# A change to a kernel

A Trainium2 kernel in Tile for eight cores. Each change is traced through the code before it is run; then its result is given, and at the end why.

## The inputs

From the reference program:

~~~python
D_MODEL = 1024
BATCH = 1
SEQ = 256
DEPTH = 1
CHUNK = 64
N_META = 16
POOL_WIDTH = 512
POOL_WINDOWS = (2, 4, 8, 16)
POOL_GROUPS = len(POOL_WINDOWS)
POOL_GROUP_DIM = POOL_WIDTH // POOL_GROUPS
POOL_OUT_DIM = D_MODEL // POOL_GROUPS
CONV_WIDTH = 512
CONV_KERNEL = 31
N_BRANCHES = 2
IN_COLS = POOL_WIDTH + 2 * CONV_WIDTH + N_BRANCHES * D_MODEL
N_EXPERTS = 32
TOP_K = 4
D_EXPERT = D_MODEL
SWIGLU_LIMIT = 7.0
SWIGLU_ALPHA = 1.702
MOE_BLOCK = 256
RMS_EPS = 1e-5
LN_EPS = 1e-5
kernel_name = "hybrid_pool_conformerconv_moe_block"
_drawn_inputs = setup_float32
def setup_float32(seed: int = 0) -> dict:
    key = jax.random.key(0)
    ks = jax.random.split(key, 24)
    f32 = jnp.float32
    n = lambda k, s, sc: jax.random.normal(k, s, f32) * sc
    L_ = DEPTH
    return {
        "x": n(ks[0], (BATCH, SEQ, D_MODEL), 1.0),
        "meta_tokens": n(ks[1], (N_META, D_MODEL), 1.0),
        "norm_mix_g": 1.0 + n(ks[2], (L_, D_MODEL), 0.05),
        "w_in": n(ks[3], (L_, D_MODEL, IN_COLS), D_MODEL ** -0.5),
        "b_in": n(ks[4], (L_, IN_COLS), 0.02),
        "w_pool_grp": n(ks[5], (L_, POOL_GROUPS, POOL_GROUP_DIM, POOL_OUT_DIM), POOL_GROUP_DIM ** -0.5),
        "pool_scale": 1.0 + n(ks[6], (L_, D_MODEL), 0.1),
        "w_dwconv": n(ks[7], (L_, CONV_KERNEL, CONV_WIDTH), CONV_KERNEL ** -0.5),
        "b_dwconv": n(ks[8], (L_, CONV_WIDTH), 0.02),
        "conv_ln_g": 1.0 + n(ks[9], (L_, CONV_WIDTH), 0.05),
        "conv_ln_b": n(ks[10], (L_, CONV_WIDTH), 0.02),
        "w_pw2": n(ks[11], (L_, CONV_WIDTH, D_MODEL), CONV_WIDTH ** -0.5),
        "b_pw2": n(ks[12], (L_, D_MODEL), 0.02),
        "w_out": n(ks[13], (L_, D_MODEL, D_MODEL), D_MODEL ** -0.5),
        "norm_ffn_g": 1.0 + n(ks[14], (L_, D_MODEL), 0.05),
        "router_w": n(ks[15], (L_, D_MODEL, N_EXPERTS), D_MODEL ** -0.5),
        "router_b": n(ks[16], (L_, N_EXPERTS), 0.01),
        "w_gate_up": n(ks[17], (L_, N_EXPERTS, D_MODEL, 2 * D_EXPERT), D_MODEL ** -0.5),
        "b_gate_up": n(ks[18], (L_, N_EXPERTS, 2 * D_EXPERT), 0.02),
        "w_down": n(ks[19], (L_, N_EXPERTS, D_EXPERT, D_MODEL), D_EXPERT ** -0.5),
        "b_down": n(ks[20], (L_, N_EXPERTS, D_MODEL), 0.02),
        "norm_final_g": 1.0 + n(ks[21], (D_MODEL,), 0.05),
    }
def setup_float32(seed=0):
    import zlib
    import numpy as np
    out = dict(_drawn_inputs(seed))
    spreads = {}
    factors = {'b_gate_up': 5.768, 'b_down': 6.568}
    for name, (base, spread) in spreads.items():
        noise = np.random.default_rng([zlib.crc32(name.encode()), seed]).standard_normal(out[name].shape)
        drawn = base * np.exp(spread * noise) if base else spread * noise
        out[name] = __import__('jax').numpy.asarray(drawn.astype(out[name].dtype))
    for name, factor in factors.items():
        out[name] = (out[name] * factor).astype(out[name].dtype)
    return out
def setup_inputs():
    return {k: jnp.asarray(v).astype(jnp.bfloat16) for k, v in setup_float32(0).items()}
~~~

## The kernel

This version passes the check below. Parts that the changes do not touch are left out, as marked.

~~~python
import concourse.bass as bass
from concourse import mybir
BF = mybir.dt.bfloat16
F32 = mybir.dt.float32
HF = mybir.dt.float16
ALU = mybir.AluOpType
ACT = mybir.ActivationFunctionType
AX = mybir.AxisListType
C8 = ("core_a", "core_b", "hbm")
RG = [list(range(8))]
D = 1024
NM = 16
L = 272
NE = 4
CAP = 64
EPS = 1e-5
def input_shard_spec():
    return {
# ... lines 19 to 22 left out
        "w_pw2": (None, None, C8),
        "b_pw2": (None, C8),
        "w_out": (None, C8, None),
        "w_gate_up": (None, C8, None, None),
        "b_gate_up": (None, C8, None),
        "w_down": (None, C8, None, None),
        "b_down": (None, C8, None),
    }
def kernel(tc, ins, outs):
    nc = tc.nc
    out = outs[0]
    pid = nc.partition_id()
    def sync_dep(later, earlier, why):
        tc.add_manual_dep(
# ... lines 37 to 42 stand in the diff
        wp = st.enter_context(tc.tile_pool(name="wp", bufs=2))
        wpc = st.enter_context(tc.tile_pool(name="wpc", bufs=1))
        est = contextlib.ExitStack()
        sb = est.enter_context(tc.tile_pool(name="sb", bufs=1))
        c_all = cst.tile([128, 8, 128], HF, name="c_all")
        recv1 = cst.tile([128, 2048], HF, name="recv1")
        hn_all = cst.tile([128, 8, 256], HF, name="hn_all")
        g_all = cst.tile([128, 2, 32], F32, name="g_all")
        recv2 = cst.tile([128, 2048], HF, name="recv2")
        o_all = cst.tile([128, 8, 256], BF, name="o_all")
        ones = cst.tile([128, 128], BF, name="ones")
        nc.vector.memset(ones[:], 1.0)
        ident = cst.tile([128, 128], BF, name="ident")
        nc.gpsimd.affine_select(ident[:], ones[:], pattern=[[-1, 128]], base=0, channel_multiplier=1,
                                compare_op=ALU.is_equal, fill=0.0)
        identh = cst.tile([128, 128], HF, name="identh")
        nc.vector.tensor_copy(identh[:], ident[:])
        tri = cst.tile([128, 128], BF, name="tri")
        nc.gpsimd.affine_select(tri[:], ones[:], pattern=[[1, 128]], base=0, channel_multiplier=-1,
                                compare_op=ALU.is_gt, fill=0.0)
# ... lines 63 to 78 stand in the diff
        wi = ins["w_in"][0].rearrange("(k p) n -> p k n", p=128)
        rows = sb.tile([64, 128], BF, name="rows")
        b5 = sb.tile([1, 512], BF, name="b5")
        grp = pid // 2
        nc.sync.dma_start(out=xt[0][:], in_=ins["x"][0, 0:128, :])
        nc.sync.dma_start(out=xt[1][:], in_=ins["x"][0, 128:256, :])
        nc.sync.dma_start(out=xm[:], in_=ins["meta_tokens"][:, :])
        nc.sync.dma_start(out=w_in[:, :, 128:192], in_=wi[:, :, bass.ds(512 + pid * 64, 64)])
        nc.sync.dma_start(out=w_in[:, :, 192:256], in_=wi[:, :, bass.ds(1024 + pid * 64, 64)])
        nc.sync.dma_start(out=w_in[:, :, 0:128], in_=wi[:, :, bass.ds(grp * 128, 128)])
        nc.sync.dma_start(out=w_in[:, :, 256:384], in_=wi[:, :, bass.ds(1536 + pid * 128, 128)])
        nc.sync.dma_start(out=w_in[:, :, 384:512], in_=wi[:, :, bass.ds(2560 + pid * 128, 128)])
        nc.vector.memset(rows[:], 0.0)
        nc.scalar.dma_start(out=rows[0:8, :], in_=ins["norm_mix_g"][0].rearrange("(r c) -> r c", c=128))
        nc.scalar.dma_start(out=rows[32:47, :], in_=ins["w_dwconv"][0, 0:30, :].rearrange("(r two) c -> r (two c)", two=2))
        nc.scalar.dma_start(out=rows[47:48, 0:64], in_=ins["w_dwconv"][0, 30:31, :])
        bi = ins["b_in"]
        nc.scalar.dma_start(out=b5[:, 128:256].rearrange("o (a c) -> o a c", a=2),
                            in_=bi[:, 512:1536].rearrange("o (a c) -> o a c", a=2)[:, :, bass.ds(pid * 64, 64)])
        nc.scalar.dma_start(out=b5[:, 0:128], in_=bi[:, bass.ds(grp * 128, 128)])
        nc.scalar.dma_start(out=b5[:, 256:512].rearrange("o (a c) -> o a c", a=2),
                            in_=bi[:, 1536:3584].rearrange("o (a c) -> o a c", a=2)[:, :, bass.ds(pid * 128, 128)])
        nc.gpsimd.dma_start(out=rows[16:17, :], in_=ins["pool_scale"][:, :])
        nc.gpsimd.dma_start(out=rows[17:18, :], in_=ins["b_pw2"][:, :])
        nc.gpsimd.dma_start(out=rows[24:28, :], in_=ins["conv_ln_g"][0].rearrange("(r c) -> r c", c=128))
        nc.gpsimd.dma_start(out=rows[28:32, :], in_=ins["conv_ln_b"][0].rearrange("(r c) -> r c", c=128))
        nc.gpsimd.dma_start(out=rows[8:16, :], in_=ins["norm_ffn_g"][0].rearrange("(r c) -> r c", c=128))
        bdw = sb.tile([1, 64], BF, name="bdw")
# ... lines 107 to 129 stand in the diff
        prev = []
        def load_gu(e, pool):
            g_l = []
            for k in range(8):
                t_ = pool.tile([128, 2048], BF, name=f"gu{k}", tag=f"gu{k}")
                g_l.append(t_)
                i_ = nc.sync.dma_start(out=t_[:], in_=wgu[0, e, k * 128:(k + 1) * 128, :])
                if len(prev) >= 3:
                    sync_dep(i_, prev[-3], "pace")
                prev.append(i_)
            gu_t.append(g_l)
# ... lines 141 to 150 stand in the diff
        for e in range(2):
# ... lines 152 to 163 stand in the diff
        for q in range(4):
            nc.vector.tensor_copy(m4[:, q * 32:(q + 1) * 32], id32[:])
        ident2 = cst.tile([128, 64], BF, name="ident2")
        nc.vector.tensor_tensor(ident2[:], ident[:, 0:64], ident[:, 64:128], op=ALU.add)
        ptab = cst.tile([128, 8, 4], F32, name="ptab")
        nc.vector.memset(ptab[:], 0.0)
        for g, w in enumerate((2, 4, 8, 16)):
            nc.vector.memset(ptab[:, 2 * g:2 * g + 2, g:g + 1], 1.0 / w)
# ... lines 172 to 179 stand in the diff
                    return pp.tile([128, n], dt, name="bank", tag="bank")
                pr_ps = bank(BF)
                nc.tensor.transpose(pr_ps[:, 0:64], rows[:], ident[0:64, 0:64])
                cols = cst.tile([128, 64], F32, name="cols")
# ... lines 184 to 199 stand in the diff
                nc.vector.memset(ss[:], 1.0)
                junk = sb.tile([128, D], BF, name="junk", tag="tA0")
                junk2 = sb.tile([128, D], BF, name="junk2", tag="tA1")
                nc.scalar.activation(junk[:], xt[0][:], ACT.Square, accum_out=ss[:, 0:1])
                nc.vector.scalar_tensor_tensor(out=junk2[:], in0=xt[1][:], scalar=1.0, in1=xt[1][:], op0=ALU.mult,
                                               op1=ALU.mult, accum_out=ss[:, 1:2])
                junk3 = sb.tile([NM, D], BF, name="junk3", tag="tC")
# ... lines 207 to 213 stand in the diff
                nc.vector.tensor_scalar(xsm[:], xm[:], rs[0:NM, 2:3], None, op0=ALU.mult)
                nc.vector.tensor_scalar(xs[1][:], xt[1][:], rs[:, 1:2], None, op0=ALU.mult)
                xT = sb.tile([128, 8, L], HF, name="xT", tag="tD")
                for k in range(8):
                    tp = bank(HF)
                    ks = slice(k * 128, (k + 1) * 128)
                    nc.tensor.transpose(tp[:, 0:NM], xsm[:, ks], identh[0:NM, 0:NM])
                    nc.tensor.transpose(tp[:, NM:NM + 128], xs[0][:, ks], identh[:])
                    nc.tensor.transpose(tp[:, NM + 128:L], xs[1][:, ks], identh[:])
                    if k % 2:
                        nc.scalar.activation(xT[:, k, :], tp[:, 0:L], ACT.Copy, scale=g_mix(k))
                    else:
                        nc.vector.tensor_scalar(xT[:, k, :], tp[:, 0:L], g_mix(k), None, op0=ALU.mult)
                def proj(c0, t0):
                    ps = bank()
                    nc.tensor.matmul(ps[:, 0:L - t0], b5[:, c0:c0 + 128], onel[:, t0:L], start=True, stop=False)
                    for k in range(8):
                        nc.tensor.matmul(ps[:, 0:L - t0], w_in[:, k, c0:c0 + 128], xT[:, k, t0:L],
# ... lines 232 to 234 left out
                a2 = sb.tile([128, 288], HF, name="a2")
                nc.vector.memset(a2[:], 0.0)
                sg = sb.tile([128, L], F32, name="sg", tag="sg")
                nc.scalar.activation(sg[0:64, :], ps_vg[64:128, 0:L], ACT.Sigmoid)
                nc.vector.tensor_tensor(a2[0:64, 14:14 + L], ps_vg[0:64, 0:L], sg[0:64, :], op=ALU.mult)
                nc.scalar.copy(a2[64:128, 13:13 + L], a2[0:64, 14:14 + L])
                ps_u = proj(0, 0)
                c_ps = bank()
                for t in range(2):
                    o_ = c_ps[:, t * 64:(t + 1) * 64]
                    nc.tensor.matmul(o_, ones[0:1, :], bdw[:], start=True, stop=False)
                    for pr in range(16):
                        k0 = 2 * pr + t * 128
                        nc.tensor.matmul(o_, a2[:, k0:k0 + 128], wdiag[:, pr, :], start=False, stop=pr == 15)
                c_sb = sb.tile([128, 128], HF, name="c_sb")
# ... lines 250 to 255 stand in the diff
                sgb = sb.tile([128, 256], F32, name="sgb")
                nc.scalar.activation(sga[:], ps_ga[:, 0:256], ACT.Sigmoid)
                nc.scalar.activation(sgb[:], ps_gb[:, 0:256], ACT.Sigmoid)
                u = sb.tile([128, L], F32, name="u", tag="u")
                nc.vector.tensor_copy(u[:], ps_u[:, 0:L])
                win = [u]
                for i, w in enumerate((1, 2, 4, 8)):
                    s_ = sb.tile([128, L], F32, name=f"win{i}", tag="win", bufs=3)
                    lo = 2 * w - 1
                    nc.vector.tensor_tensor(s_[:, lo:L], win[-1][:, lo:L], win[-1][:, lo - w:L - w], op=ALU.add)
                    win.append(s_)
                dacc = u
                for g in range(4):
                    n_ = sb.tile([128, 256], HF if g == 3 else F32, name=f"dacc{g}", tag="dacc", bufs=2)
                    nc.vector.scalar_tensor_tensor(out=n_[:], in0=win[g + 1][:, NM:L], scalar=pcoef[:, g:g + 1],
                                                   in1=u[:, NM:L] if g == 0 else dacc[:], op0=ALU.mult,
                                                   op1=ALU.subtract if g == 0 else ALU.add)
                    dacc = n_
                ya_ps = bank()
                nc.tensor.matmul(ya_ps[:, 0:256], w_pool[:], dacc[:], start=True, stop=True)
                m1 = sb.tile([128, 256], F32, name="m1")
                nc.vector.scalar_tensor_tensor(out=m1[:], in0=ya_ps[:, 0:256], scalar=cols[:, 16:17], in1=sga[:],
                                               op0=ALU.mult, op1=ALU.mult)
                st6 = sb.tile([128, 2, 6], F32, name="st6")
                mv = sb.tile([128, 2, 2], F32, name="mv")
                cn = sb.tile([128, 2, 512], HF, name="cn", tag="tA0")
                lrs = sb.tile([128, 2], F32, name="lrs")
                cview = c_all[:].rearrange("p r (t c) -> p t r c", t=2)
                ccop = sb.tile([128, 2, 512], HF, name="ccop", tag="tA1")
# ... lines 285 to 290 left out
                for t in range(2):
                    nc.vector.tensor_scalar(cn[:, t, :], ccop[:, t, :], mv[:, t, 0:1], lrs[:, t:t + 1],
                                            op0=ALU.subtract, op1=ALU.mult)
                sl = sb.tile([128, 4, 256], HF, name="sl", tag="tC")
                yb_ps = bank()
                for k in range(4):
                    tp = bank(HF)
                    for t in range(2):
                        nc.tensor.transpose(tp[:, t * 128:(t + 1) * 128], cn[:, t, k * 128:(k + 1) * 128], identh[:])
                    nc.scalar.activation(sl[:, k, :], tp[:, 0:256], ACT.Silu, scale=cols[:, 24 + k:25 + k],
                                         bias=cols[:, 28 + k:29 + k])
                    nc.tensor.matmul(yb_ps[:, 0:256], w_pw2[:, k, :], sl[:, k, :], start=k == 0, stop=k == 3)
                m2 = sb.tile([128, 256], F32, name="m2", tag="sg")
                nc.vector.scalar_tensor_tensor(out=m2[:], in0=yb_ps[:, 0:256], scalar=cols[:, 17:18], in1=sgb[:],
                                               op0=ALU.add, op1=ALU.mult)
                mixed = sb.tile([128, 256], HF, name="mixed")
                nc.vector.tensor_tensor(mixed[:], m1[:], m2[:], op=ALU.add)
                part1 = sb.tile([128, 2048], HF, name="part1", tag="tD")
                for t in range(2):
                    for h in range(2):
                        ps = bank()
                        nc.tensor.matmul(ps[:], mixed[:, t * 128:(t + 1) * 128], w_out[:, h * 512:(h + 1) * 512],
                                         start=True, stop=True)
                        o_ = part1[:, t * 1024 + h * 512:t * 1024 + (h + 1) * 512]
                        if h:
                            nc.scalar.copy(o_, ps[:])
                        else:
                            nc.vector.tensor_copy(o_, ps[:])
                inc = cc.remote_dma_broadcast_einops(recv1[:], part1[:], remote_sem=s_r1,
                                                     rearrange="R (S j) f -> S (R j) f")
                cc.wait_inc(s_r1, inc, acquire=[recv1[:]])
# ... lines 322 to 339 stand in the diff
                hjunk = sb.tile([128, 256], BF, name="hjunk")
                nc.scalar.activation(hjunk[:], hq_ps[:, 0:256], ACT.Square, accum_out=ssq[:])
                hgT = sb.tile([128, 8, 32], F32, name="hgT", tag="u")
                nc.vector.tensor_tensor(hgT[:], hT_ps[:, 0:256].rearrange("p (k t) -> p k t", k=8),
                                        cols[:, 8:16].unsqueeze(2).to_broadcast([128, 8, 32]), op=ALU.mult)
                sm_ps = bank()
                nc.tensor.matmul(sm_ps[:, 0:1], m4[:], ssq[:], start=True, stop=True)
                hrs = sb.tile([128, 1], F32, name="hrs")
                nc.vector.tensor_scalar(hrs[:], sm_ps[:, 0:1], 1.0 / D, EPS, op0=ALU.mult, op1=ALU.add)
                nc.gpsimd.tensor_tensor(hrs[:], hrs[:], nhalf[:, 0:1], op=ALU.pow)
                hnq = sb.tile([128, 256], HF, name="hnq")
                nc.vector.tensor_scalar(hnq[:], hq[:], hrs[:], None, op0=ALU.mult)
                inc = cc.remote_dma_broadcast_einops(hn_all[:], hnq[:], remote_sem=s_hn,
                                                     repeat="R (i j) f -> S (R j) i f", sizes={"j": 16})
                cc.wait_inc(s_hn, inc, acquire=[hn_all[:]])
                lg_ps = bank()
                rb_ps = bank()
                nc.tensor.matmul(rb_ps[0:32, 0:32], ones[0:1, 0:32], rb[:], start=True, stop=True)
                rbb = sb.tile([32, 32], F32, name="rbb")
                nc.vector.tensor_copy(rbb[:], rb_ps[0:32, 0:32])
                for k in range(8):
                    nc.tensor.matmul(lg_ps[0:32, 0:32], hgT[:, k, :], rw32[:, k, :], start=k == 0, stop=k == 7)
                lg = sb.tile([32, 32], F32, name="lg")
                nc.vector.scalar_tensor_tensor(out=lg[:], in0=lg_ps[0:32, 0:32], scalar=hrs[0:32, :], in1=rbb[:],
                                               op0=ALU.mult, op1=ALU.add)
# ... lines 365 to 367 left out
                nc.vector.tensor_scalar(nm[:], m8[:, 0:1], -1.0, None, op0=ALU.mult)
                ex = sb.tile([32, 32], F32, name="ex")
                nc.scalar.activation(ex[:], lg[:], ACT.Exp, bias=nm[:])
                exm = sb.tile([32, 32], F32, name="exm")
                es = sb.tile([32, 1], F32, name="es")
                nc.vector.scalar_tensor_tensor(out=exm[:], in0=lg[:], scalar=m8[:, 3:4], in1=ex[:], op0=ALU.is_ge,
                                               op1=ALU.mult, accum_out=es[:])
                nc.vector.reciprocal(es[:], es[:])
                gt = sb.tile([32, 32], F32, name="gt")
                nc.vector.tensor_scalar(gt[:], exm[:], es[:], None, op0=ALU.mult)
                inc = cc.remote_dma_broadcast_einops(g_all[:], gt[:], remote_sem=s_g,
                                                     repeat="R (t j) e -> S (R j) t e", sizes={"j": 16})
                cc.wait_inc(s_g, inc, acquire=[g_all[:]])
            est.close()
            wp3 = st.enter_context(tc.tile_pool(name="wp3", bufs=1, reuse_waits="tile"))
            lt = st.enter_context(tc.tile_pool(name="lt", bufs=1, reuse_waits="tile"))
# ... lines 384 to 390 stand in the diff
                g4 = lt.tile([128, 2, 4], F32, name="g4")
                nc.vector.tensor_copy(g4[:], g_all[:, :, bass.ds(pid * 4, 4)])
                g4b = lt.tile([128, 2, 4], BF, name="g4b")
                nc.vector.tensor_copy(g4b[:], g4[:])
                mk = lt.tile([128, 2, 4], BF, name="mk")
                nc.vector.tensor_scalar(mk[:], g4[:], 0.0, None, op0=ALU.is_gt)
                rk_ps = bank()
                nc.tensor.matmul(rk_ps[:, 0:4], tri[:], mk[:, 0, :], start=True, stop=True)
                nc.tensor.matmul(rk_ps[:, 4:8], tri[:], mk[:, 1, :], start=True, stop=False)
                nc.tensor.matmul(rk_ps[:, 4:8], ones[:], mk[:, 0, :], start=False, stop=True)
                pos = lt.tile([128, 8], F32, name="pos")
                nc.vector.scalar_tensor_tensor(out=pos[:], in0=rk_ps[:, 0:8], scalar=1.0,
                                               in1=mk[:].rearrange("p t e -> p (t e)"), op0=ALU.add, op1=ALU.mult)
                S = lt.tile([128, 8, CAP], HF, name="S")
                nc.vector.tensor_tensor(S[:], iota1[:].unsqueeze(1).to_broadcast([128, 8, CAP]),
                                        pos[:].unsqueeze(2).to_broadcast([128, 8, CAP]), op=ALU.is_equal)
                xg = lt.tile([128, 8, NE * CAP], HF, name="xg")
                for k in range(8):
                    ps = bank()
                    for t in range(2):
                        q, f = (k // 2), (k % 2) * 128
                        nc.tensor.matmul(ps[:, 0:256], hn_all[:, q * 2 + t, f:f + 128],
                                         S[:, t * 4:(t + 1) * 4, :].rearrange("p e s -> p (e s)"),
                                         start=t == 0, stop=t == 1)
                    if k % 2:
                        nc.scalar.activation(xg[:, k, :], ps[:, 0:256], ACT.Copy, scale=g_ffn(k))
                    else:
                        nc.vector.tensor_scalar(xg[:, k, :], ps[:, 0:256], g_ffn(k), None, op0=ALU.mult)
                sgT = lt.tile([128, NE, 2, 128], HF, name="sgT")
                for t in range(2):
                    Sg = lt.tile([128, NE, 2, CAP], HF, name=f"Sg{t}")
                    nc.gpsimd.tensor_tensor(Sg[:, :, 0, :], S[:, t * 4:(t + 1) * 4, :],
                                            g4b[:, t, :].unsqueeze(2).to_broadcast([128, NE, CAP]), op=ALU.mult)
                    nc.gpsimd.tensor_copy(Sg[:, :, 1, :], Sg[:, :, 0, :])
                    ps = bank(HF)
                    for e in range(NE):
                        nc.tensor.transpose(ps[:, e * 128:(e + 1) * 128], Sg[:, e].rearrange("p a s -> p (a s)"), identh[:])
                    nc.vector.tensor_copy(sgT[:, :, t, :], ps[:, 0:512].rearrange("p (e n) -> p e n", e=NE))
                g4T = lt.tile([4, 2, 128], BF, name="g4T")
                ps = bank(BF)
                for t in range(2):
                    nc.tensor.transpose(ps[0:4, t * 128:(t + 1) * 128], g4b[:, t, :], ident[:])
                nc.vector.tensor_copy(g4T[:].rearrange("p t n -> p (t n)"), ps[0:4, 0:256])
                acc = [[pacc.tile([128, 512], F32, name=f"acc{t}{h}") for h in range(2)] for t in range(2)]
                for t in range(2):
                    for h in range(2):
                        nc.tensor.matmul(acc[t][h][:], g4T[:, t, :], bdn[:, h * 512:(h + 1) * 512], start=True, stop=False,
                                         skip_group_check=True)
                def gate_up(e):
                    pg, pu = bank(), bank()
                    for gi, ps in ((0, pg), (1, pu)):
# ... lines 442 to 447 stand in the diff
                                nc.tensor.matmul(ps[:, m * CAP:(m + 1) * CAP], gu_t[e][k][:, c0:c0 + 128],
                                                 xg[:, k, e * CAP:(e + 1) * CAP],
                                                 start=False, stop=k == 7, skip_group_check=True)
# ... lines 451 to 457 stand in the diff
                    nc.vector.tensor_tensor(gs[:], ga[:], sg_[:], op=ALU.mult)
# ... lines 459 to 465 stand in the diff
                        for h in range(2):
                            nc.tensor.matmul(py[h * 64:(h + 1) * 64, :], av[:, k, :],
                                             dn_t[e][k // 2][:, k % 2, h * 512:(h + 1) * 512],
                                             start=k == 0, stop=k == 7, tile_position=(0, h * 64), skip_group_check=True)
                    ysb = lt.tile([128, 512], HF, name="ysb", bufs=2)
                    nc.scalar.copy(ysb[:], py[:])
                    return ysb
                def combine(e, ysb):
# ... lines 474 to 520 stand in the diff
                cc.wait_inc(s_o, inc, acquire=[o_all[:]])
        ov = out[0].rearrange("(t p) (q f) -> p t q f", t=2, q=4)
        oa = o_all[:].rearrange("p (q t) f -> p t q f", t=2)
        nc.sync.dma_start(out=ov[:, 0], in_=oa[:, 0])
        nc.scalar.dma_start(out=ov[:, 1], in_=oa[:, 1])
~~~

## The check

Each version is built for the chip and then run in the instruction-level simulator with its race detector on. The run must end, and the outputs must be finite and agree with the reference within bounds. A version can fail by a data race, a semaphore race, a deadlock, NaN or inf, wrong values, a read of memory that it has not written, or a refusal by the build. The simulator fills memory that was never written with NaN and refuses most reads of bytes that still belong to an earlier tile. Tile gives a tile its slot at its first write; tiles of one tag take their slots in the order in which the code first writes them, while other ready work may be reordered; a deadlock over slots is found when the kernel is built.

## Change 1, to the kernel above

~~~diff
--- before.py
+++ after.py
@@ -37,6 +37,11 @@
             later.ins, earlier.ins.name,
             mybir.DependencyInfo(mybir.DependencyClass.Sync, mybir.DependencyReason.DATA),
             reason=why)
+    def after(later, earlier):
+        tc.add_manual_dep(
+            later.ins, earlier.ins.name,
+            mybir.DependencyInfo(mybir.DependencyClass.NoSync, mybir.DependencyReason.DATA),
+            reason="issue order")
     import contextlib
     with contextlib.ExitStack() as st:
         cst = st.enter_context(tc.tile_pool(name="cst", bufs=1))
@@ -63,16 +68,12 @@
         iota1 = cst.tile([128, CAP], F32, name="iota1")
         nc.gpsimd.iota(iota1[:], pattern=[[1, CAP]], base=1, channel_multiplier=0,
                        allow_small_or_imprecise_dtypes=True)
-        onesw = cst.tile([8, 8, 64], BF, name="onesw")
-        nc.vector.memset(onesw[:], 1.0)
-        e8 = cst.tile([8, 8, 64], BF, name="e8")
-        nc.gpsimd.affine_select(e8[:], onesw[:], pattern=[[-1, 8], [0, 64]], base=0, channel_multiplier=1,
-                                compare_op=ALU.is_equal, fill=0.0)
-        q4 = cst.tile([4, 4, 32], BF, name="q4")
-        nc.gpsimd.affine_select(q4[:], onesw[0:4, 0:4, 0:32], pattern=[[-1, 4], [0, 32]], base=0,
-                                channel_multiplier=1, compare_op=ALU.is_equal, fill=0.0)
         nhalf = cst.tile([128, 4], F32, name="nhalf")
         nc.vector.memset(nhalf[:], -0.5)
+        eps1 = cst.tile([128, 1], F32, name="eps1")
+        nc.vector.memset(eps1[:], EPS)
+        warm = cst.tile([128, 4], F32, name="warm")
+        nc.scalar.activation(warm[:], nhalf[:], ACT.Sigmoid)
         xt = [sb.tile([128, D], BF, name=f"x{i}") for i in range(2)]
         xm = sb.tile([NM, D], BF, name="xm")
         w_in = sb.tile([128, 8, 512], BF, name="w_in")
@@ -107,23 +108,6 @@
         nc.gpsimd.dma_start(out=bdw[:], in_=ins["b_dwconv"][:, :])
         w_pool = sb.tile([128, 128], BF, name="w_pool")
         nc.gpsimd.dma_start(out=w_pool[:], in_=ins["w_pool_grp"][0, 0])
-        w_pw2 = sb.tile([128, 4, 128], BF, name="w_pw2")
-        nc.gpsimd.dma_start(out=w_pw2[:], in_=ins["w_pw2"][0].rearrange("(k p) n -> p k n", p=128))
-        w_out = sb.tile([128, D], BF, name="w_out")
-        nc.gpsimd.dma_start(out=w_out[:], in_=ins["w_out"][0])
-        xown = sb.tile([32, D], BF, name="xown")
-        xv = ins["x"][0].rearrange("(t q) d -> t q d", t=2)
-        nc.gpsimd.dma_start(out=xown[:], in_=xv[:, bass.ds(pid * 16, 16), :])
-        rw = sb.tile([128, 8, 32], BF, name="rw")
-        nc.gpsimd.dma_start(out=rw[:], in_=ins["router_w"][0].rearrange("(k p) n -> p k n", p=128))
-        rb = sb.tile([1, 32], BF, name="rb")
-        nc.gpsimd.dma_start(out=rb[:], in_=ins["router_b"][:, :])
-        bgu = cst.tile([8, NE, 2, 128], BF, name="bgu")
-        nc.gpsimd.dma_start(out=bgu[:], in_=ins["b_gate_up"][0].rearrange("e (g m p) -> m e g p", g=2, p=128))
-        bdn = cst.tile([NE, D], BF, name="bdn")
-        nc.gpsimd.dma_start(out=bdn[:], in_=ins["b_down"][0])
-        gfin = sb.tile([4, 256], BF, name="gfin")
-        nc.gpsimd.dma_start(out=gfin[:], in_=ins["norm_final_g"].rearrange("(q f) -> q f", q=4))
         wgu = ins["w_gate_up"]
         wdn = ins["w_down"]
         gu_t, dn_t = [], []
@@ -141,10 +125,15 @@
         def load_dn(e, pool):
             d_l = []
             for k in range(4):
-                t_ = pool.tile([128, 2, 1024], BF, name=f"dn{k}", tag=f"dn{k}")
+                t_ = pool.tile([128, 2048], BF, name=f"dn{k}", tag=f"dn{k}")
+                if e < NE - 1:
+                    src = wdn[0, e, k * 256:(k + 1) * 256, :].rearrange("(a p) n -> p a n", p=128)
+                    t_ = t_[:].rearrange("p (a n) -> p a n", a=2)
+                else:
+                    src = wdn[0, e, :, k * 256:(k + 1) * 256].rearrange("(a p) n -> p a n", p=128)
+                    t_ = t_[:].rearrange("p (a n) -> p a n", a=8)
                 d_l.append(t_)
-                i_ = nc.sync.dma_start(
-                    out=t_[:], in_=wdn[0, e, k * 256:(k + 1) * 256, :].rearrange("(a p) n -> p a n", p=128))
+                i_ = nc.sync.dma_start(out=t_, in_=src)
                 sync_dep(i_, prev[-3], "pace")
                 prev.append(i_)
             dn_t.append(d_l)
@@ -152,12 +141,14 @@
             load_gu(e, wp)
             load_dn(e, wp)
         load_gu(2, wpc)
-        sel = cst.tile([128, 2, 32], BF, name="sel")
+        sel = cst.tile([128, 2, 32], HF, name="sel")
         nc.vector.memset(sel[:], 0.0)
         for t in range(2):
             with nc.allow_low_precision("0/1 sums"):
                 nc.vector.tensor_reduce(out=sel[:, t, t * 16:(t + 1) * 16],
                                         in_=ident[:].rearrange("p (r j) -> p j r", r=8), axis=AX.X, op=ALU.add)
+        identf = cst.tile([128, 128], F32, name="identf")
+        nc.vector.tensor_copy(identf[:], ident[:])
         m4 = cst.tile([128, 128], F32, name="m4")
         id32 = cst.tile([128, 32], F32, name="id32")
         nc.vector.tensor_reduce(out=id32[:], in_=ident[:].rearrange("p (q j) -> p j q", q=4), axis=AX.X, op=ALU.add)
@@ -172,8 +163,8 @@
         pcoef = cst.tile([128, 4], F32, name="pcoef")
         nc.vector.tensor_copy(pcoef[:], ptab[:, bass.ds(pid, 1), :].rearrange("p a g -> p (a g)"))
         with tc.collective(replica_groups=RG, shared_outs=[c_all[:], recv1[:], hn_all[:], g_all[:], recv2[:], o_all[:]],
-                           sems=6) as cc:
-            s_c, s_r1, s_hn, s_g, s_r2, s_o = cc.sems
+                           sems=7) as cc:
+            s_c, s_r1, s_hn, s_g, s_f, s_f3, s_o = cc.sems
             with tc.psum_pool(name="psA", bufs=8) as pp:
                 def bank(dt=F32):
                     n = 512 if dt == F32 else 1024
@@ -184,16 +175,6 @@
                 nc.vector.tensor_copy(cols[:], pr_ps[:, 0:64])
                 g_mix = lambda k: cols[:, k:k + 1]
                 g_ffn = lambda k: cols[:, 8 + k:9 + k]
-                wdiag = sb.tile([128, 16, 64], BF, name="wdiag")
-                nc.gpsimd.tensor_tensor(
-                    wdiag[:], ident2[:].unsqueeze(1).to_broadcast([128, 16, 64]),
-                    cols[:, 32:48].unsqueeze(2).to_broadcast([128, 16, 64]), op=ALU.mult)
-                rw32 = sb.tile([128, 8, 32], F32, name="rw32")
-                nc.gpsimd.tensor_copy(rw32[:], rw[:])
-                gf_ps = bank()
-                nc.tensor.matmul(gf_ps[:, 0:256], q4[:].rearrange("a b c -> a (b c)"), gfin[:], start=True, stop=True)
-                gfb = cst.tile([128, 256], F32, name="gfb")
-                nc.scalar.copy(gfb[:], gf_ps[:, 0:256])
                 onel = sb.tile([1, L], BF, name="onel")
                 nc.vector.memset(onel[:], 1.0)
                 ss = sb.tile([128, 3], F32, name="ss")
@@ -207,7 +188,39 @@
                 nc.scalar.activation(junk3[:], xm[:], ACT.Square, accum_out=ss[0:NM, 2:3])
                 rs = sb.tile([128, 3], F32, name="rs")
                 nc.vector.tensor_scalar(rs[:], ss[:], 1.0 / D, EPS, op0=ALU.mult, op1=ALU.add)
-                nc.gpsimd.tensor_tensor(rs[:], rs[:], nhalf[:, 0:3], op=ALU.pow)
+                pow_i = nc.gpsimd.tensor_tensor(rs[:], rs[:], nhalf[:, 0:3], op=ALU.pow)
+                wdiag = sb.tile([128, 16, 64], BF, name="wdiag")
+                wd_i = nc.gpsimd.tensor_tensor(
+                    wdiag[:], ident2[:].unsqueeze(1).to_broadcast([128, 16, 64]),
+                    cols[:, 32:48].unsqueeze(2).to_broadcast([128, 16, 64]), op=ALU.mult)
+                after(wd_i, pow_i)
+                def pool_dma(**kw):
+                    after(nc.gpsimd.dma_start(**kw), wd_i)
+                w_pw2 = sb.tile([128, 4, 128], BF, name="w_pw2")
+                pool_dma(out=w_pw2[:], in_=ins["w_pw2"][0].rearrange("(k p) n -> p k n", p=128))
+                w_out = sb.tile([128, D], BF, name="w_out")
+                pool_dma(out=w_out[:], in_=ins["w_out"][0])
+                xown = sb.tile([32, D], BF, name="xown")
+                xv = ins["x"][0].rearrange("(t q) d -> t q d", t=2)
+                pool_dma(out=xown[:], in_=xv[:, bass.ds(pid * 16, 16), :])
+                rw = sb.tile([128, 8, 32], BF, name="rw")
+                pool_dma(out=rw[:], in_=ins["router_w"][0].rearrange("(k p) n -> p k n", p=128))
+                rb = sb.tile([1, 32], BF, name="rb")
+                pool_dma(out=rb[:], in_=ins["router_b"][:, :])
+                bgu = cst.tile([8, NE, 2, 128], BF, name="bgu")
+                pool_dma(out=bgu[:], in_=ins["b_gate_up"][0].rearrange("e (g m p) -> m e g p", g=2, p=128))
+                bdn = cst.tile([NE, D], BF, name="bdn")
+                pool_dma(out=bdn[:], in_=ins["b_down"][0])
+                gfin = sb.tile([4, 256], BF, name="gfin")
+                pool_dma(out=gfin[:], in_=ins["norm_final_g"].rearrange("(q f) -> q f", q=4))
+                onesw = cst.tile([8, 8, 64], BF, name="onesw")
+                nc.vector.memset(onesw[:], 1.0)
+                e8 = cst.tile([8, 8, 64], BF, name="e8")
+                nc.gpsimd.affine_select(e8[:], onesw[:], pattern=[[-1, 8], [0, 64]], base=0, channel_multiplier=1,
+                                        compare_op=ALU.is_equal, fill=0.0)
+                q4 = cst.tile([4, 4, 32], BF, name="q4")
+                nc.gpsimd.affine_select(q4[:], onesw[0:4, 0:4, 0:32], pattern=[[-1, 4], [0, 32]], base=0,
+                                        channel_multiplier=1, compare_op=ALU.is_equal, fill=0.0)
                 xs = [sb.tile([128, D], HF, name=f"xs{i}", tag=f"tA{i}") for i in range(2)]
                 xsm = sb.tile([NM, D], HF, name="xsm", tag="tC")
                 nc.vector.tensor_scalar(xs[0][:], xt[0][:], rs[:, 0:1], None, op0=ALU.mult)
@@ -250,6 +263,12 @@
                 nc.vector.tensor_copy(c_sb[:], c_ps[:, 0:128])
                 inc = cc.remote_dma_broadcast_einops(c_all[:], c_sb[:], remote_sem=s_c, repeat="R p f -> S p R f")
                 cc.wait_inc(s_c, inc, acquire=[c_all[:]])
+                rw32 = sb.tile([128, 8, 32], F32, name="rw32")
+                nc.gpsimd.tensor_copy(rw32[:], rw[:])
+                gf_ps = bank()
+                nc.tensor.matmul(gf_ps[:, 0:256], q4[:].rearrange("a b c -> a (b c)"), gfin[:], start=True, stop=True)
+                gfb = cst.tile([128, 256], F32, name="gfb")
+                nc.scalar.copy(gfb[:], gf_ps[:, 0:256])
                 ps_ga = proj(256, NM)
                 ps_gb = proj(384, NM)
                 sga = sb.tile([128, 256], F32, name="sga")
@@ -322,18 +341,21 @@
                 hq_ps = bank()
                 hT_ps = bank()
                 for q in range(4):
-                    o_ = hq_ps[q * 32:(q + 1) * 32, 0:256]
-                    for t in range(2):
-                        nc.tensor.matmul(o_, sel[:, t, :], recv1[:, t * 1024 + q * 256:t * 1024 + (q + 1) * 256],
-                                         start=t == 0, stop=False, tile_position=(0, q * 32))
-                    nc.tensor.matmul(o_, ident[0:32, 0:32], xown[:, q * 256:(q + 1) * 256], start=False, stop=True,
-                                     tile_position=(0, q * 32))
+                    nc.tensor.matmul(hq_ps[q * 32:(q + 1) * 32, 0:256], ident[0:32, 0:32], xown[:, q * 256:(q + 1) * 256],
+                                     start=True, stop=False, tile_position=(0, q * 32), skip_group_check=True)
                 for k in range(8):
-                    o_ = hT_ps[:, k * 32:(k + 1) * 32]
-                    for t in range(2):
-                        nc.tensor.matmul(o_, recv1[:, t * 1024 + k * 128:t * 1024 + (k + 1) * 128], sel[:, t, :],
-                                         start=t == 0, stop=False)
-                    nc.tensor.matmul(o_, xown[:, k * 128:(k + 1) * 128], ident[0:32, 0:32], start=False, stop=True)
+                    nc.tensor.matmul(hT_ps[:, k * 32:(k + 1) * 32], xown[:, k * 128:(k + 1) * 128], ident[0:32, 0:32],
+                                     start=k == 0, stop=False, skip_group_check=True)
+                for t in range(2):
+                    for q in range(4):
+                        nc.tensor.matmul(hq_ps[q * 32:(q + 1) * 32, 0:256], sel[:, t, :],
+                                         recv1[:, t * 1024 + q * 256:t * 1024 + (q + 1) * 256],
+                                         start=False, stop=t == 1, tile_position=(0, q * 32), skip_group_check=True)
+                for t in range(2):
+                    for k in range(8):
+                        nc.tensor.matmul(hT_ps[:, k * 32:(k + 1) * 32],
+                                         recv1[:, t * 1024 + k * 128:t * 1024 + (k + 1) * 128], sel[:, t, :],
+                                         start=False, stop=t == 1, skip_group_check=True)
                 hq = cst.tile([128, 256], F32, name="hq")
                 nc.vector.tensor_copy(hq[:], hq_ps[:, 0:256])
                 ssq = sb.tile([128, 1], F32, name="ssq")
@@ -384,7 +406,8 @@
             load_dn(2, wp3)
             load_gu(3, wp)
             load_dn(3, wp)
-            with tc.psum_pool(name="acc", bufs=1) as pacc, tc.psum_pool(name="psB", bufs=4) as pp:
+            with tc.psum_pool(name="acc", bufs=1) as pacc, tc.psum_pool(name="pf", bufs=1) as pf, \
+                    tc.psum_pool(name="psB", bufs=3) as pp:
                 def bank(dt=F32):
                     n = 512 if dt == F32 else 1024
                     return pp.tile([128, n], dt, name="bankB", tag="bankB")
@@ -442,6 +465,8 @@
                         nc.tensor.matmul(ps[:], bgu[:, e, gi, :], e8[:].rearrange("a b c -> a (b c)"), start=True,
                                          stop=False, skip_group_check=True)
                     for k in range(8):
+                        if k == 4:
+                            yield
                         for gi, ps in ((0, pg), (1, pu)):
                             for m in range(8):
                                 c0 = gi * 1024 + m * 128
@@ -451,7 +476,9 @@
                     ga = lt.tile([128, 512], HF, name="ga", bufs=2)
                     nc.vector.tensor_scalar(ga[:], pg[:], 7.0, None, op0=ALU.min)
                     sg_ = lt.tile([128, 512], HF, name="sgm", bufs=2)
-                    nc.scalar.activation(sg_[:], ga[:], ACT.Sigmoid, scale=1.702)
+                    sig_i = nc.scalar.activation(sg_[:], ga[:], ACT.Sigmoid, scale=1.702)
+                    if e == NE - 1:
+                        after(nc.scalar.activation(warm[:], ones[:, 0:4], ACT.Sqrt), sig_i)
                     up = lt.tile([128, 512], HF, name="up", bufs=2)
                     nc.vector.tensor_scalar(up[:], pu[:], 7.0, -7.0, op0=ALU.min, op1=ALU.max)
                     gs = lt.tile([128, 512], HF, name="gs", bufs=2)
@@ -459,7 +486,7 @@
                     av = lt.tile([128, 8, CAP], HF, name="av", bufs=2)
                     nc.vector.scalar_tensor_tensor(out=av[:].rearrange("p m s -> p (m s)"), in0=up[:], scalar=1.0,
                                                    in1=gs[:], op0=ALU.add, op1=ALU.mult)
-                    return av
+                    yield av
                 def down(e, av):
                     py = bank()
                     for k in range(8):
@@ -474,47 +501,84 @@
                     for t in range(2):
                         for h in range(2):
                             nc.tensor.matmul(acc[t][h][:], sgT[h * 64:(h + 1) * 64, e, t, :],
-                                             ysb[h * 64:(h + 1) * 64, :], start=False, stop=e == NE - 1,
+                                             ysb[h * 64:(h + 1) * 64, :], start=False, stop=False,
                                              tile_position=(h * 64, 0), skip_group_check=True)
+                def down_q(py, c, av):
+                    for k in range(8):
+                        for h in range(2):
+                            nc.tensor.matmul(py[h * 64:(h + 1) * 64, c * 128:(c + 1) * 128], av[:, k, :],
+                                             dn_t[NE - 1][c][:, k, h * 128:(h + 1) * 128], start=k == 0, stop=k == 7,
+                                             tile_position=(0, h * 64), skip_group_check=True)
+                    yq = lt.tile([128, 128], HF, name="yq", bufs=2)
+                    if c % 2:
+                        nc.vector.tensor_copy(yq[:], py[:, c * 128:(c + 1) * 128])
+                    else:
+                        nc.scalar.copy(yq[:], py[:, c * 128:(c + 1) * 128])
+                    return yq
+                def combine_q(c, yq):
+                    for t in range(2):
+                        for h in range(2):
+                            c0 = (c % 2) * 256 + h * 128
+                            nc.tensor.matmul(acc[t][c // 2][:, c0:c0 + 128], sgT[h * 64:(h + 1) * 64, NE - 1, t, :],
+                                             yq[h * 64:(h + 1) * 64, :], start=False, stop=True,
+                                             tile_position=(h * 64, 0), skip_group_check=True)
+                f_ps = pf.tile([128, 512], F32, name="f_ps")
+                part2 = lt.tile([128, 4, 2, 256], HF, name="part2")
+                ssf = lt.tile([128, 1], F32, name="ssf")
+                fjunk = lt.tile([128, 256], BF, name="fjunk")
+                def sum_q(qs):
+                    for q in qs:
+                        for t in range(2):
+                            nc.tensor.matmul(f_ps[q * 32:(q + 1) * 32, 0:256], sel[:, t, :],
+                                             recv2[:, q * 512 + t * 256:q * 512 + (t + 1) * 256],
+                                             start=False, stop=t == 1, tile_position=(0, q * 32), skip_group_check=True)
+                    ps_ = slice(qs[0] * 32, (qs[-1] + 1) * 32)
+                    nc.scalar.activation(fjunk[ps_, :], f_ps[ps_, 0:256], ACT.Square, accum_out=ssf[ps_, :])
                 with tc.manual_schedule(engines={mybir.EngineType.PE}):
-                    av = gate_up(0)
-                    ysb = None
-                    for e in range(NE):
-                        nxt = gate_up(e + 1) if e + 1 < NE else None
-                        if ysb is not None:
-                            combine(e - 1, ysb)
-                        ysb = down(e, av)
-                        av = nxt
-                    combine(NE - 1, ysb)
-                part2 = lt.tile([128, 2048], HF, name="part2")
-                for t in range(2):
-                    for h in range(2):
-                        o_ = part2[:, t * 1024 + h * 512:t * 1024 + (h + 1) * 512]
-                        if h:
-                            nc.scalar.copy(o_, acc[t][h][:])
-                        else:
-                            nc.vector.tensor_copy(o_, acc[t][h][:])
-                inc = cc.remote_dma_broadcast_einops(recv2[:], part2[:], remote_sem=s_r2,
-                                                     rearrange="R (S j) f -> S (R j) f")
-                cc.wait_inc(s_r2, inc, acquire=[recv2[:]])
-                f_ps = bank()
-                for q in range(4):
-                    o_ = f_ps[q * 32:(q + 1) * 32, 0:256]
+                    nc.tensor.matmul(f_ps[:, 0:256], identf[:], hq[:], start=True, stop=False, skip_group_check=True)
+                    g = [gate_up(e) for e in range(NE)]
+                    run = lambda e: [v for v in g[e]][-1]
+                    av0 = run(0)
+                    av1 = run(1)
+                    y0 = down(0, av0)
+                    av2 = run(2)
+                    combine(0, y0)
+                    y1 = down(1, av1)
+                    next(g[3])
+                    combine(1, y1)
+                    y2 = down(2, av2)
+                    av3 = next(g[3])
+                    combine(2, y2)
+                    py = bank()
+                    yq = [None] * 4
+                    for c in range(3):
+                        yq[c] = down_q(py, c, av3)
+                        if c:
+                            combine_q(c - 1, yq[c - 1])
+                    combine_q(2, yq[2])
                     for t in range(2):
-                        nc.tensor.matmul(o_, sel[:, t, :], recv2[:, t * 1024 + q * 256:t * 1024 + (q + 1) * 256],
-                                         start=t == 0, stop=t == 1, tile_position=(0, q * 32))
-                fh = lt.tile([128, 256], F32, name="fh")
-                nc.vector.tensor_tensor(fh[:], f_ps[:, 0:256], hq[:], op=ALU.add)
-                fjunk = lt.tile([128, 256], BF, name="fjunk")
-                ssf = lt.tile([128, 1], F32, name="ssf")
-                nc.scalar.activation(fjunk[:], fh[:], ACT.Square, accum_out=ssf[:])
-                sm2 = bank()
-                nc.tensor.matmul(sm2[:, 0:1], m4[:], ssf[:], start=True, stop=True)
-                frs = lt.tile([128, 1], F32, name="frs")
-                nc.vector.tensor_scalar(frs[:], sm2[:, 0:1], 1.0 / D, EPS, op0=ALU.mult, op1=ALU.add)
-                nc.gpsimd.tensor_tensor(frs[:], frs[:], nhalf[:, 0:1], op=ALU.pow)
+                        nc.vector.tensor_copy(part2[:, 0:2, t, :], acc[t][0][:].rearrange("p (q f) -> p q f", q=2))
+                        nc.scalar.copy(part2[:, 2, t, :], acc[t][1][:, 0:256])
+                    inc = cc.remote_dma_broadcast_einops(
+                        recv2[:, 0:1536], part2[:, 0:3].rearrange("p q t f -> p (q t f)"), remote_sem=s_f,
+                        rearrange="R (S j) f -> S (R j) f")
+                    yq[3] = down_q(py, 3, av3)
+                    combine_q(3, yq[3])
+                    nc.vector.tensor_copy(part2[:, 3, 0, :], acc[0][1][:, 256:512])
+                    nc.scalar.copy(part2[:, 3, 1, :], acc[1][1][:, 256:512])
+                    inc3 = cc.remote_dma_broadcast_einops(
+                        recv2[:, 1536:2048], part2[:, 3].rearrange("p t f -> p (t f)"), remote_sem=s_f3,
+                        rearrange="R (S j) f -> S (R j) f")
+                    cc.wait_inc(s_f, inc, acquire=[recv2[:, 0:1536]])
+                    sum_q([0, 1, 2])
+                    cc.wait_inc(s_f3, inc3, acquire=[recv2[:, 1536:2048]])
+                    sum_q([3])
+                    sm2 = bank()
+                    nc.tensor.matmul(sm2[:, 0:1], m4[:], ssf[:], start=True, stop=True)
+                std = lt.tile([128, 1], F32, name="std")
+                nc.scalar.activation(std[:], sm2[:, 0:1], ACT.Sqrt, scale=1.0 / D, bias=eps1[:])
                 oq = lt.tile([128, 256], BF, name="oq")
-                nc.vector.scalar_tensor_tensor(out=oq[:], in0=fh[:], scalar=frs[:], in1=gfb[:], op0=ALU.mult,
+                nc.vector.scalar_tensor_tensor(out=oq[:], in0=f_ps[:, 0:256], scalar=std[:], in1=gfb[:], op0=ALU.divide,
                                                op1=ALU.mult)
                 inc = cc.remote_dma_broadcast_einops(o_all[:], oq[:], remote_sem=s_o,
                                                      repeat="R (i j) f -> S (R j) i f", sizes={"j": 16})
~~~

### Trace

1. The diff, hunk by hunk.
 - `after` adds a NoSync edge.
 - `onesw`, `e8` and `q4` move later. `eps1` and `warm` are new in `cst`, and `warm` is written by a Sigmoid.
 - Eight GpSimd loads move after `wd_i`.
 - `load_dn` makes `dn` tiles [128,2048] and stores views. Expert 3 uses column blocks.
 - `sel` becomes HF, and `identf` (F32, 512 B) is new.
 - Semaphores go from six to seven: `s_r2` becomes `s_f` and `s_f3`.
 - `wdiag`, `rw32` and `gfb` move.
 - `hq_ps`/`hT_ps` sums are reordered with `xown` first.
 - PSUM pools become acc 4, pf 1, psB 3.
 - `gate_up` becomes a generator, with a Sqrt warm-up at the last expert.
 - `down_q`, `combine_q`, `sum_q` and a split final exchange are new; the final normalisation uses Sqrt and divide.

2. GpSimd order. Could the new edges form a cycle? `pow_i` needs `ss`, from `xt` and `xm` on the sync queue. `wd_i` needs `cols`, from `rows`, whose GpSimd loads are not given `after`. The delayed loads feed `w_pw2`, `w_out`, `xown`, `rw`, `rb`, `bgu`, `bdn` and `gfin`. None feeds `pow_i` or `wd_i`, so no cycle. Each moved tile is written under its name before its first printed read: `gf_ps` comes after `gfin` and `q4`, and `rw32` after `rw`. `e8` is used only in `gate_up`.

3. Space. The new `cst` bytes are 512 + 4 + 16 = 532. Printed tiles in bytes: `wp` 2 × 49152 = 98304, `wpc` 32768, `cst` about 30260, `sb` about 49950. The total is about 211280 against about 208 KiB. The margin is thin and some tiles are left out, but the growth is small. In the late phase `sb` is gone, so `wp3` and `lt` have room. PSUM: 4 + 1 + 3 = 8 banks. No overflow shows.

4. Expert 3 weights. The source is `wdn[0, e, :, k * 256:(k + 1) * 256]`, giving [128,8,256], 2048 elements, equal to the tile. `down_q` reads `dn_t[NE - 1][c][:, k, h * 128:(h + 1) * 128]`: row block k, output columns c·256 + h·128. For e < 3 the view [128,2,1024] matches `[:, k % 2, h * 512:...]`. Indices agree.

5. Early sums. `hT_ps` has `start=k == 0` only. Does k = 1 find clean bits? The k = 0 matmul writes 128 partitions, so it clears the whole bank on all quadrants; k = 1..7 find clear bits and overwrite, and the later t = 0, 1 matmuls add. This is the idiom the Trainium skill's PSUM page allows: start only on the first group, disjoint columns. `hq_ps` starts each quadrant separately, and different quadrants keep separate bits. `sel` in HF holds 0/1 and matches `recv1`.

6. psB slots and tag order. pg0, pu0, pg1 fill three; pu1 waits for pg0, read by `ga`. Then py0, pg2, pu2, py1. `next(g[3])` writes pg3 and pu3 and holds them; py2 takes the third. After `av3`, pg3 and pu3 are read and the last `py` fits, then `sm2`. `av` has two buffers: av2 needs av0, read by `down(0)`, which PE runs before `run(2)` ends. av3 needs av1, read by `down(1)`, earlier. `yq` has two: yq2 needs `combine_q(0)`, issued before `down_q(2)`; yq3 needs `combine_q(1)`, issued before too. No slot cycle.

7. `down_q` in `py`. Each c starts again in the same bank and quadrants, which clears the bits of column block c−1. That group already stopped, and only its data is read. h = 0 and h = 1 are column tiles (`tile_position=(0, h * 64)`) on different quadrants, which may share a bank. The `yq` copy against the next c is a two-engine pair in one bank of one tensor, which Tile serialises.

8. `combine_q`, first trip c = 0, t = 0. For h = 0: output `acc[0][0][:, 0:128]`, K rows 0–63, `tile_position=(0, 0)`. For h = 1: output `acc[0][0][:, 128:256]`, K rows 64–127, `tile_position=(64, 0)`. Columns are right: c0 = (c % 2)·256 + h·128, as in step 4. But both outputs lie in the same bank and on all 128 partitions, from two different row tiles. The next instruction pair, t = 1, is in `acc[1][0]`; the two of one t are adjacent.

9. Was that so before? The old `combine` wrote `acc[t][h]`: h = 0 and h = 1 went to different tiles, hence banks. The new code indexes `acc[t][c // 2]` for both h.

10. Does anything order the two? They are both TensorE instructions, so only queue order applies, and they touch disjoint row groups, which run concurrently. The Trainium skill's PSUM page says different row tiles cannot access one bank at the same time, that software must keep them apart, and that two such writes into one bank × quadrant raise the collision error. Neither is dependent on the other's result: `yq` was ready for both, and each accumulates at its own columns. No wait stands between them. The pattern repeats at c = 1 (columns 256:384 and 384:512), c = 2 and c = 3 (`acc[t][1]`). This holds on every schedule, since PE follows the written order.

11. Final exchange. `part2` is q·512 + t·256; `recv2[:, 0:1536]` covers q = 0..2 and 1536:2048 covers q = 3, with separate semaphores `s_f` and `s_f3`, so one wait cannot be met by the other's increments. `sum_q` reads matching columns after the wait that acquires them. `f_ps` is seeded by `identf` × `hq` with start, which sets bits on all quadrants; later matmuls add. Column tiles at q·32 with full K are not row tiles. ACT reads partitions 0:96 then 96:128; Tile orders them against PE.

12. Normalisation. `std` = sqrt(sum/D + EPS) with `eps1` written at the start; `f_ps` divided by `std` times `gfb` equals the former product. Only one input of the Vector op is in PSUM. `warm` is never read.

13. Weighing. Layout, slots, bits and semaphores close. What stays open is step 8: concurrent row tiles 0 and 64 into one accumulator bank at `combine_q(0)`, certain in every schedule and before any output. The remaining doubt is whether the check reports it, though a PSUM bank conflict is a kind of race. The forecast is a PSUM bank conflict in `combine_q`.

Verdict before the run: it fails with a data race (chance of passing: 30 in 100).

### Result

The version failed with a data race.

~~~text
concourse.bass_interp.WorkerRaceCondition: Worker process crashed during simulation: 1 (exit code 1), 2 (exit code 1), 3 (exit code 1), 4 (exit code 1), 5 (exit code 1), 6 (exit code 1), 7 (exit code 1), 8 (exit code 1)
Worker 1 raised bass_rust.PsumBankConflict: PSUM bank conflict (core 0): PE WRITE(acc00_722) and the earlier PE WRITE(acc00_722) both use PSUM bank 0, partitions 0-31, and nothing orders them: the earlier instruction is PE instruction #1602 and engine PE is only synchronized with PE instructions through #1568. PSUM collision: two Tensor Engine matmuls from different row tiles (stationary operands at SBUF partitions 0 and 64, tiling mode 64x128) write the same PSUM bank quadrant (partitions 0-127 and 0-127) without ordering. The PE array runs different row tiles of one tiling mode concurrently; [cut]
Prior Instruction I-1412 :  PE Matmult out=[dt.float32@acc00_722_set:[[512, 128], [1, 128]]] in=[dt.float16@yq_1392_set:[[128, 64], [1, 128]], dt.float16@sgT_698_set+768:[[1024, 64], [1, 128]]] start_tensor_calc=False stop_tensor_calc=True tile_size=(64, 128) tile_position=(0, 0) ldweights=False  layer=timed_kernel
Current Instruction I-1413 :  PE Matmult out=[dt.float32@acc00_722_set+128:[[512, 128], [1, 128]]] in=[dt.float16@yq_1392_set+8192:[[128, 64], [1, 128]], dt.float16@sgT_698_set+66304:[[1024, 64], [1, 128]]] start_tensor_calc=False stop_tensor_calc=True tile_size=(64, 128) tile_position=(64, 0) ldweights=False  layer=timed_kernel
Prior Instruction Traceback:
File "kernel.py", line 557, in kernel
combine_q(c - 1, yq[c - 1])
File "kernel.py", line 522, in combine_q
nc.tensor.matmul(acc[t][c // 2][:, c0:c0 + 128], sgT[h * 64:(h + 1) * 64, NE - 1, t, :],
~~~

## Trying a fix

Step 8 found this fault, with steps 9 and 10: I-1412 and I-1413 are `combine_q(0)` at t = 0, h = 0 and 1, row tiles 0 and 64 in `acc00_722`. The repair tried here is to feed `acc[t][c // 2]` only from row tile (c // 2)·64, as `combine` does.

~~~diff
--- before.py
+++ after.py
@@ -505,22 +505,23 @@
                                              tile_position=(h * 64, 0), skip_group_check=True)
                 def down_q(py, c, av):
+                    p0 = (c // 2) * 64
+                    c0 = (c % 2) * 256
                     for k in range(8):
-                        for h in range(2):
-                            nc.tensor.matmul(py[h * 64:(h + 1) * 64, c * 128:(c + 1) * 128], av[:, k, :],
-                                             dn_t[NE - 1][c][:, k, h * 128:(h + 1) * 128], start=k == 0, stop=k == 7,
-                                             tile_position=(0, h * 64), skip_group_check=True)
-                    yq = lt.tile([128, 128], HF, name="yq", bufs=2)
+                        nc.tensor.matmul(py[p0:p0 + 64, c0:c0 + 256], av[:, k, :],
+                                         dn_t[NE - 1][c][:, k, :], start=k == 0, stop=k == 7,
+                                         tile_position=(0, p0), skip_group_check=True)
+                    yq = lt.tile([128, 256], HF, name="yq", bufs=2)
                     if c % 2:
-                        nc.vector.tensor_copy(yq[:], py[:, c * 128:(c + 1) * 128])
+                        nc.vector.tensor_copy(yq[p0:p0 + 64, :], py[p0:p0 + 64, c0:c0 + 256])
                     else:
-                        nc.scalar.copy(yq[:], py[:, c * 128:(c + 1) * 128])
+                        nc.scalar.copy(yq[p0:p0 + 64, :], py[p0:p0 + 64, c0:c0 + 256])
                     return yq
                 def combine_q(c, yq):
+                    p0 = (c // 2) * 64
+                    c0 = (c % 2) * 256
                     for t in range(2):
-                        for h in range(2):
-                            c0 = (c % 2) * 256 + h * 128
-                            nc.tensor.matmul(acc[t][c // 2][:, c0:c0 + 128], sgT[h * 64:(h + 1) * 64, NE - 1, t, :],
-                                             yq[h * 64:(h + 1) * 64, :], start=False, stop=True,
-                                             tile_position=(h * 64, 0), skip_group_check=True)
+                        nc.tensor.matmul(acc[t][c // 2][:, c0:c0 + 256], sgT[p0:p0 + 64, NE - 1, t, :],
+                                         yq[p0:p0 + 64, :], start=False, stop=True,
+                                         tile_position=(p0, 0), skip_group_check=True)
                 f_ps = pf.tile([128, 512], F32, name="f_ps")
                 part2 = lt.tile([128, 4, 2, 256], HF, name="part2")
~~~

Both combines now write `acc[t][0]` from row tile 0 and `acc[t][1]` from row tile 64, so no accumulator bank sees two row tiles of that mode. All 256 columns of a block keep their weights and places. The two `yq` slots grow by 512 bytes per partition in total, which the space freed by `sb` should hold. The remaining doubt is the split exchange and `sum_q`, which the failed run never reached. Chance of passing: 83 in 100.

The patched version stopped with an error in the simulator.

~~~text
concourse.bass_interp.WorkerFailure: Worker process crashed during simulation: 1 (exit code 1), 2 (exit code 1), 4 (exit code 1), 5 (exit code 1), 6 (exit code 1), 7 (exit code 1)
Worker 1 raised NotImplementedError: DVE TensorScalarPtr wait:S[Activation_88]>=40 out=[dt.bfloat16@oq_1449_set:[[256, 128], [1, 256]]] in=[dt.float32@f_ps_730_set:[[512, 128], [1, 256]], dt.float32@std_1447_set:[[1, 128], [1, 1]], dt.float32@gfb_415_set:[[256, 128], [1, 256]]] op0=AluOpType.divide reverse0=False op1=AluOpType.mult reverse1=False apply_transpose=False is_tensor_scalar_addr=False is_scalar_tensor_tensor=True is_tensor_tensor_scan=False negate_second_output=False  update:S[DVE_88]++1 layer=timed_kernel: divide has no VectorE implementation on trn2 (neuron-cc rejects it); use GpS [cut]
(The other workers' errors are in this exception's `raised`, and on stderr.)
~~~

### A second try, on top of the first

The first fault is gone: the run passed every `combine_q`, the split exchange and `sum_q`, and reached the last Vector op. A second fault, hidden behind it, now shows. The message names the DVE instruction that writes `oq_1449_set` from `f_ps`, `std` and `gfb` with `op0=AluOpType.divide`, and says that divide has no VectorE implementation on trn2; its end is cut. Change 1 brought in `op0=ALU.divide`: the old code multiplied by `frs`, a power of -0.5, and the new `std` is the square root itself. Step 12 checked the algebra, not the operation. The repair must supply 1/`std` and multiply. `nc.vector.reciprocal(es[:], es[:])` is already used earlier, so the same form on `std` keeps the Sqrt route; GpSimd could not read `f_ps`, which lies in PSUM. No other printed op divides.

~~~diff
--- before.py
+++ after.py
@@ -579,6 +579,7 @@
                 std = lt.tile([128, 1], F32, name="std")
                 nc.scalar.activation(std[:], sm2[:, 0:1], ACT.Sqrt, scale=1.0 / D, bias=eps1[:])
+                nc.vector.reciprocal(std[:], std[:])
                 oq = lt.tile([128, 256], BF, name="oq")
-                nc.vector.scalar_tensor_tensor(out=oq[:], in0=f_ps[:, 0:256], scalar=std[:], in1=gfb[:], op0=ALU.divide,
+                nc.vector.scalar_tensor_tensor(out=oq[:], in0=f_ps[:, 0:256], scalar=std[:], in1=gfb[:], op0=ALU.mult,
                                                op1=ALU.mult)
                 inc = cc.remote_dma_broadcast_einops(o_all[:], oq[:], remote_sem=s_o,
~~~

Multiplying by the reciprocal of `std` gives the same normalisation with operations that the kernel already uses on Vector. `std` stays above zero through `eps1`, and Tile orders the in-place reciprocal between the activation and the product. No tile or byte is added. What remains unseen is the last broadcast, unchanged in form, and the comparison of values, where a wrong index in the new column blocks would show. Chance of passing: 90 in 100.

The patched version passed the check.

The last run confirms that the patched version passes the check, though it was not run on a chip. The patch cures both faults: each accumulator bank is fed by one row tile of the 64-row mode, and Vector multiplies by a reciprocal. It gives up the two-row-tile and two-column-tile pairs of expert 3's `combine_q` and `down_q`, and the change's divide. The early exchange of three quarters stays.

## Why change 1 failed

The deciding rule, in the message and on the Trainium skill's PSUM page: different row tiles may not access one PSUM bank at the same time, and software must keep them apart. Queue order on PE does not do so. `combine`, changed only in its `stop`, was protected because `acc[t][h]` gave each row tile its own bank.

The second rule comes from the second run's message: VectorE on trn2 has no divide, and neuron-cc rejects the instruction. The old code had none, since it multiplied by `frs`.

On the first fault a chip would raise an error: the skill page measured error 1004 at four or more fp32 columns per matmul for such a pair, and these write 128.

The trace in hindsight. The forecast was right about the reported failure. Steps 8 to 10 decided it, and the failing pair is the one that step 8 worked out for c = 0, t = 0. The result settles step 13's doubt whether the check reports such a pair.

The trace did not foresee the second fault. Step 12 showed that dividing by `std` equals the former product, but did not ask whether Vector can divide, so step 13 left only step 8 open.

Step 3 left some tiles uncounted in its space margin. The patched version, with `yq` larger still, was built and passed, so the space suffices.

To carry over. When a matmul that is split into row tiles by `tile_position=(h * 64, 0)` gets a new output slice, check that each row tile still writes its own PSUM bank, or that a wait or an explicit drain orders the matmuls that share one; neither disjoint columns of one bank nor the queue order of PE separates them. When a change swaps an operation such as `ALU.mult` for `ALU.divide`, check that the engine has it, not only that the algebra agrees.
